# A change to a kernel

A Trainium2 kernel in Tile. Each change is traced through the code before it is run; then its result is given, and at the end why.

## The reference

~~~python
import jax, jax.numpy as jnp
from jax import lax
import numpy as np
D_MODEL = 1024
BATCH = 1
SEQ = 1024
DEPTH = 1
D_MIX = D_MODEL
D_CONV = D_MIX // 2
CONV_GROUPS = 8
CONV_GROUP_DIM = D_CONV // CONV_GROUPS
CONV_WIDTH = 3
GDN_HEADS = 4
GDN_HEAD_DIM = (D_MIX - D_CONV) // GDN_HEADS
GDN_WIDTH = GDN_HEADS * GDN_HEAD_DIM
GDN_CONV_WIDTH = 4
GDN_CHUNK = 64
D_FF = 2816
NORM_EPS = 1e-6
D_IN_PROJ = 3 * D_CONV + 4 * GDN_WIDTH + 2 * GDN_HEADS
kernel_name = 'hybrid_conv_gdn_macaron'
def rmsnorm(x, w, eps=NORM_EPS):
    xf = x.astype(jnp.float32)
    y = xf * lax.rsqrt(jnp.mean(xf * xf, axis=-1, keepdims=True) + eps)
    return (y * w.astype(jnp.float32)).astype(x.dtype)
def l2norm(x, eps=NORM_EPS):
    return x * lax.rsqrt(jnp.sum(x * x, axis=-1, keepdims=True) + eps)
def swiglu_ffn(x, w_in, w_out):
    gate, up = jnp.split(x @ w_in, 2, axis=-1)
    return (jax.nn.silu(gate) * up) @ w_out
def causal_depthwise_conv(x, w):
    K, C = w.shape
    return lax.conv_general_dilated(
        x, w[:, None, :].astype(x.dtype), window_strides=(1,), padding=[(K - 1, 0)],
        dimension_numbers=('NWC', 'WIO', 'NWC'), feature_group_count=C)
def short_conv_mixer(b_gate, c_gate, h, conv_w, out_gain):
    y = b_gate * causal_depthwise_conv(c_gate * h, conv_w)
    bsz, t, _ = y.shape
    y = rmsnorm(y.reshape(bsz, t, CONV_GROUPS, CONV_GROUP_DIM),
                out_gain.reshape(CONV_GROUPS, CONV_GROUP_DIM))
    return y.reshape(bsz, t, D_CONV)
def gated_delta_rule_chunked(q, k, v, g, beta):
    bsz, t, nh, dk = q.shape
    dv = v.shape[-1]
    c = GDN_CHUNK
    n = t // c
    q = q * (dk ** -0.5)
    to_chunks = lambda a: a.reshape(bsz, n, c, nh, a.shape[-1]).transpose(0, 3, 1, 2, 4)
    q, k, v = to_chunks(q), to_chunks(k), to_chunks(v)
    beta = beta.reshape(bsz, n, c, nh).transpose(0, 3, 1, 2)
    g = jnp.cumsum(g.reshape(bsz, n, c, nh).transpose(0, 3, 1, 2), axis=-1)
    k_beta = k * beta[..., None]
    v_beta = v * beta[..., None]
    causal = jnp.tril(jnp.ones((c, c), dtype=bool))
    strict = jnp.tril(jnp.ones((c, c), dtype=bool), -1)
    gdiff = g[..., :, None] - g[..., None, :]
    decay = jnp.exp(jnp.where(causal, gdiff, -jnp.inf))
    lower = jnp.where(strict, jnp.einsum('bhncd,bhnsd->bhncs', k_beta, k) * decay, 0.0)
    rhs = jnp.concatenate([v_beta, k_beta * jnp.exp(g)[..., None]], axis=-1)
    sol = lax.linalg.triangular_solve(lower, rhs, left_side=True, lower=True, unit_diagonal=True)
    u, w = sol[..., :dv], sol[..., dv:]
    attn_intra = jnp.where(causal, jnp.einsum('bhncd,bhnsd->bhncs', q, k) * decay, 0.0)
    q_dec = q * jnp.exp(g)[..., None]
    k_dec = k * jnp.exp(g[..., -1:] - g)[..., None]
    g_last = jnp.exp(g[..., -1])
    xs = tuple(jnp.moveaxis(a, 2, 0) for a in (q_dec, k_dec, u, w, attn_intra, g_last))
    def step(state, inp):
        q_c, k_c, u_c, w_c, a_c, gl = inp
        v_new = u_c - jnp.einsum('bhck,bhkv->bhcv', w_c, state)
        o_c = jnp.einsum('bhck,bhkv->bhcv', q_c, state) + jnp.einsum('bhcs,bhsv->bhcv', a_c, v_new)
        state = state * gl[..., None, None] + jnp.einsum('bhck,bhcv->bhkv', k_c, v_new)
        return state, o_c
    s0 = jnp.zeros((bsz, nh, dk, dv), jnp.float32)
    _, o = lax.scan(step, s0, xs)
    return o.transpose(1, 0, 3, 2, 4).reshape(bsz, t, nh, dv)
def gated_deltanet_mixer(q, k, v, z, b, a, conv_w, A_log, dt_bias, norm_w):
    bsz, t, _ = q.shape
    qkv = jax.nn.silu(causal_depthwise_conv(jnp.concatenate([q, k, v], axis=-1), conv_w))
    q, k, v = jnp.split(qkv.astype(jnp.float32), 3, axis=-1)
    heads = lambda a_: a_.reshape(bsz, t, GDN_HEADS, GDN_HEAD_DIM)
    q, k, v = l2norm(heads(q)), l2norm(heads(k)), heads(v)
    beta = jax.nn.sigmoid(b.astype(jnp.float32))
    g = -jnp.exp(A_log.astype(jnp.float32)) * jax.nn.softplus(a.astype(jnp.float32) + dt_bias.astype(jnp.float32))
    o = gated_delta_rule_chunked(q, k, v, g, beta)
    o = rmsnorm(o, norm_w) * jax.nn.silu(heads(z).astype(jnp.float32))
    return o.reshape(bsz, t, GDN_WIDTH).astype(z.dtype)
def setup_inputs(seed: int = 0) -> dict:
    key = jax.random.key(seed)
    ks = jax.random.split(key, 20)
    nrm = lambda k_, shape, fan_in: jax.random.normal(k_, shape, jnp.float32) * (fan_in ** -0.5)
    gain = lambda k_, shape: 1.0 + 0.05 * jax.random.normal(k_, shape, jnp.float32)
    L = DEPTH
    return {
        'x': jax.random.normal(ks[0], (BATCH, SEQ, D_MODEL), jnp.float32),
        'ffn1_norm': gain(ks[1], (L, D_MODEL)),
        'ffn1_w_in': nrm(ks[2], (L, D_MODEL, 2 * D_FF), D_MODEL),
        'ffn1_w_out': nrm(ks[3], (L, D_FF, D_MODEL), D_FF),
        'mix_norm': gain(ks[4], (L, D_MODEL)),
        'w_mix_in': nrm(ks[5], (L, D_MODEL, D_IN_PROJ), D_MODEL),
        'conv_short_w': nrm(ks[6], (L, CONV_WIDTH, D_CONV), CONV_WIDTH),
        'conv_out_norm': gain(ks[7], (L, D_CONV)),
        'gdn_conv_w': nrm(ks[8], (L, GDN_CONV_WIDTH, 3 * GDN_WIDTH), GDN_CONV_WIDTH),
        'gdn_A_log': jnp.log(jax.random.uniform(ks[9], (L, GDN_HEADS), jnp.float32, 1.0, 16.0)),
        'gdn_dt_bias': 1.0 + 0.1 * jax.random.normal(ks[10], (L, GDN_HEADS), jnp.float32),
        'gdn_out_norm': gain(ks[11], (L, GDN_HEAD_DIM)),
        'w_mix_out': nrm(ks[12], (L, D_MIX, D_MODEL), D_MIX),
        'ffn2_norm': gain(ks[13], (L, D_MODEL)),
        'ffn2_w_in': nrm(ks[14], (L, D_MODEL, 2 * D_FF), D_MODEL),
        'ffn2_w_out': nrm(ks[15], (L, D_FF, D_MODEL), D_FF),
        'final_norm': gain(ks[16], (D_MODEL,)),
    }
def reference(x, ffn1_norm, ffn1_w_in, ffn1_w_out, mix_norm, w_mix_in, conv_short_w, conv_out_norm,
              gdn_conv_w, gdn_A_log, gdn_dt_bias, gdn_out_norm, w_mix_out, ffn2_norm, ffn2_w_in,
              ffn2_w_out, final_norm):
    sizes = [D_CONV, D_CONV, D_CONV, GDN_WIDTH, GDN_WIDTH, GDN_WIDTH, GDN_WIDTH, GDN_HEADS, GDN_HEADS]
    splits = np.cumsum(sizes)[:-1].tolist()
    h = x
    for layer in range(DEPTH):
        h = h + 0.5 * swiglu_ffn(rmsnorm(h, ffn1_norm[layer]), ffn1_w_in[layer], ffn1_w_out[layer])
        u = rmsnorm(h, mix_norm[layer]) @ w_mix_in[layer]
        cb, cc, ch, gq, gk, gv, gz, gb, ga = jnp.split(u, splits, axis=-1)
        y_conv = short_conv_mixer(cb, cc, ch, conv_short_w[layer], conv_out_norm[layer])
        y_gdn = gated_deltanet_mixer(gq, gk, gv, gz, gb, ga, gdn_conv_w[layer], gdn_A_log[layer],
                                     gdn_dt_bias[layer], gdn_out_norm[layer])
        h = h + jnp.concatenate([y_conv, y_gdn], axis=-1) @ w_mix_out[layer]
        h = h + 0.5 * swiglu_ffn(rmsnorm(h, ffn2_norm[layer]), ffn2_w_in[layer], ffn2_w_out[layer])
    return rmsnorm(h, final_norm)
_drawn_inputs = setup_inputs
def setup_inputs(seed=0):
    import zlib
    import numpy as np
    out = dict(_drawn_inputs(seed))
    spreads = {}
    factors = {'gdn_A_log': 3.363, 'gdn_dt_bias': 8.0, 'gdn_out_norm': 3.82, 'ffn2_norm': 3.404}
    for name, (base, spread) in spreads.items():
        noise = np.random.default_rng([zlib.crc32(name.encode()), seed]).standard_normal(out[name].shape)
        drawn = base * np.exp(spread * noise) if base else spread * noise
        out[name] = __import__('jax').numpy.asarray(drawn.astype(out[name].dtype))
    for name, factor in factors.items():
        out[name] = (out[name] * factor).astype(out[name].dtype)
    return out
~~~

## The kernel

This version passes the check below. Parts that the changes do not touch are left out, as marked.

~~~python
from contextlib import ExitStack
import concourse.bass as bass
import concourse.tile as tile
from concourse import mybir
from concourse._compat import with_exitstack
F32 = mybir.dt.float32
F32R = mybir.dt.float32r
AF = mybir.ActivationFunctionType
ALU = mybir.AluOpType
P = 128
D = 1024
T = 1024
KT = D // P
KH = KT // 2
HALF = 512
NH = T // HALF
FF = 2816
NJ = FF // P
NK = NJ // 2
HEADS = 4
C = 128
NCH = T // C
CPH = NCH // NH
EPS = 1e-6
SLOTS = 56
RAWS = 8
WBUFS = 7
TEMPS = 16
# ... lines 29 to 35 stand in the diff
C_PN = C_IND + 2
C_PP = C_PN + 8
NCONST = C_PP + 8
V_N = {"ffn1": 0, "mix": 8, "ffn2": 16, "final": 24}
V_CS = 32
V_CO = V_CS + 12
V_GC = V_CO + 4
V_AL = V_GC + 48
V_DT = V_AL + 4
V_GN = V_DT + 4
NVEC = V_GN + 1
@with_exitstack
def tile_hybrid(
    ctx: ExitStack,
    tc: tile.TileContext,
    xT: bass.AP,
    xtok: bass.AP,
    w1_in: bass.AP,
    w1_out: bass.AP,
    w_qkv: bass.AP,
    w_ba: bass.AP,
    w_z: bass.AP,
    w_cv: bass.AP,
    w_mo: bass.AP,
    w2_in: bass.AP,
    w2_out: bass.AP,
    cst: bass.AP,
    eye: bass.AP,
    vec: bass.AP,
    out: bass.AP,
):
    nc = tc.nc
    PS = bass.MemoryType.PSUM
    const = ctx.enter_context(tc.tile_pool(name="const", bufs=1))
    dram = ctx.enter_context(tc.tile_pool(name="dram", bufs=1, space=bass.MemoryType.DRAM))
# ... lines 71 to 92 left out
    tasks, done_to = [], [0, 0, 0]
    def task(run=None, prep=None, load=None):
        tasks.append((load, prep, run))
    def run_tasks(to=None, between=None):
        to = len(tasks) if to is None else to
        while done_to[2] < to:
            stage = 2
            if done_to[1] < min(done_to[2] + AHEAD_PREP + 1, len(tasks)):
                stage = 0 if done_to[0] < min(done_to[1] + AHEAD_LOAD - AHEAD_PREP + 1, len(tasks)) else 1
            f = tasks[done_to[stage]][stage]
            done_to[stage] += 1
            if f is not None:
                f()
            if stage < 2:
                continue
            if between is not None:
                between()
# ... lines 110 to 140 left out
    def later(n, f):
        queue.append((count[0] + n, f))
    def tick():
        count[0] += 1
        due = [f for n, f in queue if n <= count[0]]
        queue[:] = [e for e in queue if e[0] > count[0]]
        for f in due:
            f()
    def mm3(ps, whi, wlo, xhi, xlo, start, stop):
# ... lines 150 to 152 left out
        tick()
# ... lines 154 to 157 left out
    class Norm:
        def __init__(self, hh, bank="ps"):
            self.hh, self.acc, self.rb, self.bank, self.waiting = hh, None, None, bank, []
# ... lines 161 to 167 left out
        def factor(self, total):
            ms = const.tile([P, 4], F32, name="ms", tag="ms", bufs=2)
            nc.vector.tensor_scalar(out=ms, in0=total, scalar1=1.0 / D, scalar2=EPS, op0=ALU.mult, op1=ALU.add)
            self.rs = const.tile([P, 4], F32, name="rs", tag="rs", bufs=4)
            nc.gpsimd.tensor_tensor(out=self.rs, in0=ms, in1=pneg[:, 0:4], op=ALU.pow)
# ... lines 173 to 188 left out
        def spread(self, pinned=True):
            self.rb = psum(self.bank)
            for b in range(4):
                ins = nc.tensor.matmul(out=self.rb[:, b * P:(b + 1) * P],
                                       lhsT=self.rs[:, b:b + 1].broadcast_to([P, P]),
# ... lines 194 to 197 left out
        def after(self, n, m):
            later(n, self.reduce)
            later(n + m, self.spread)
        def then(self, f):
            if self.rb is None:
                self.waiting.append(f)
            else:
                f()
    class Blocks:
# ... lines 207 to 212 left out
        def norm1(self, rb, d):
            hd_ = self.h[0][d]
            nc.vector.scalar_tensor_tensor(out=hd_, in0=hd_, scalar=self.gain(d), in1=rb,
                                           op0=ALU.mult, op1=ALU.mult)
        def split1(self, d):
            self.b["A11" if d < KH else "A12"][d % KH] = split(self.h[0][d], slot)
        def begin2(self, k):
            h2 = self.h[1]
            tc.keep_in_program_order(
                nc.scalar.activation(out=h2[k], in_=h2[k], func=AF.Copy, scale=self.gain(k)))
            nc.vector.scalar_tensor_tensor(out=h2[k], in0=h2[k + KH], scalar=self.gain(k + KH), in1=h2[k],
                                           op0=ALU.mult, op1=ALU.add)
        def sums(self, part, rb):
            h, b = self.h, self.b
            if part == 0:
                for k in range(KH):
                    s1, s2 = h[1][k], h[0][k]
                    nc.vector.tensor_tensor(out=s1, in0=s1, in1=rb, op=ALU.mult)
                    nc.vector.tensor_tensor(out=s2, in0=s2, in1=s1, op=ALU.subtract)
                    b["S1"][k] = split(s1, slot)
                    b["nS2"][k] = split(s2, slot)
            if part == 1:
                for k in range(KH):
                    a22, s2 = h[1][k + KH], h[0][k]
                    nc.vector.scalar_tensor_tensor(out=a22, in0=a22, scalar=self.gain(k + KH), in1=rb,
                                                   op0=ALU.mult, op1=ALU.mult)
                    s4 = temp(F32, "s4")
                    self.s4.append(s4)
                    pool_tt(s4, h[0][k + KH], s2, ALU.add)
                    nc.vector.tensor_tensor(out=s2, in0=s2, in1=a22, op=ALU.add)
                    b["S3"][k] = split(s2, slot)
            if part == 2:
                for k in range(KH):
                    b["A22"][k] = split(h[1][k + KH], slot)
                for k in range(KH):
                    b["S4"][k] = split(self.s4[k], slot)
    class Pair:
        def __init__(self, x, srcs, first, done):
            self.x, self.srcs, self.first, self.done = x, srcs, first, done
# ... lines 252 to 271 left out
        def run_p2(self):
            prod(self.x_ps, self.w.pop("B21"), self.x.b["A12"], False)
            self.done("C11", self.first(self.x_ps))
# ... lines 275 to 300 left out
                self.u2 = temp4(F32, "u2")
                nc.vector.tensor_tensor(out=inner(self.u2), in0=self.y, in1=inner(self.p1), op=ALU.add)
            def run_p5():
                self.z = psum()
                prod(self.z, self.w.pop("T1"), self.x.b["S1"], True)
            def run_p7():
                prod(self.y, self.w.pop("T3"), self.x.b["S3"], False)
                c = temp4(F32, "c22")
                nc.vector.tensor_tensor(out=inner(c), in0=self.y, in1=inner(self.p1), op=ALU.add)
                nc.vector.tensor_tensor(out=inner(c), in0=self.z, in1=inner(c), op=ALU.add)
                self.done("C22", c)
            def run_p4():
                prod(self.y, self.w.pop("T4"), self.x.b["A22"], False)
                nc.vector.tensor_tensor(out=inner(self.p1), in0=self.y, in1=inner(self.p1), op=ALU.add)
                self.done("C21", self.p1)
            def run_p3():
                prod(self.z, self.w.pop("B22"), self.x.b["S4"], False)
                nc.vector.tensor_tensor(out=inner(self.u2), in0=self.z, in1=inner(self.u2), op=ALU.add)
                self.done("C12", self.u2)
            yield run_p6, prep_p6, lambda: self.get("B11", "B12", "B22")
            yield run_p5, lambda: self.ready("T1", t["T1"])
            yield run_p7, lambda: self.tsum("T3", r["B22"], r["B12"], ALU.subtract)
            yield run_p4, lambda: self.tsum("T4", r["B21"], t["T2"], ALU.add), lambda: self.get("B21")
            yield run_p3, lambda: self.ready("B22")
    def all_pairs(pairs, x, norm2, between={}):
        norm2.then(lambda: x.sums(0, norm2.rb))
        for a in (0, 2):
            products = list(zip(*(p.body() for p in pairs[a:a + 2])))
            if a == 0:
                for one, two in zip(*products[:2]):
                    task(None, one[1], one[2])
                    task(None, two[1])
                for k in range(KH):
# ... lines 334 to 345 stand in the diff
            body = list(pairs[i].body())
            if EARLY <= i + 1 < len(pairs):
                body[2:2] = [pairs[i + 1].head1()]
                body[4:4] = [pairs[i + 1].head2()]
            for t in body:
                task(*t)
    def gate_pair(x, w_in, j, gs, store):
        t = {}
        def first(ps):
            c = temp4(F32, "c11")
            nc.scalar.activation(out=c[:, 3:HALF + 3], in_=ps, func=AF.Silu)
            return c
        def done(n, tile_):
            t[n] = tile_[:, 3:HALF + 3]
            if n == "C21":
                nc.scalar.activation(out=t[n], in_=t[n], func=AF.Silu)
            other = {"C11": "C12", "C12": "C11", "C21": "C22", "C22": "C21"}[n]
            if other in t:
                hf = 0 if n in ("C11", "C12") else 1
                g = t["C12"] if hf == 0 else t["C22"]
                nc.vector.tensor_tensor(out=g, in0=g, in1=t["C21" if hf else "C11"], op=ALU.mult)
                gs[j, hf] = g
                store(j, hf)
        return Pair(x, (w_in[j, 0], w_in[j, 1]), first, done)
    G_BLOCKS = ("A11", "A12", "A22", "S1", "nS2", "S3", "S4")
    def ffn_in(x, norms, w_in, name, start=None):
        gs = {}
        g_dr = {n: [dram.tile([P, HALF], F32, name=f"{name}{n}{k}") for k in range(NK)] for n in G_BLOCKS}
        def put(n, k, g):
            nc.sync.dma_start(out=g_dr[n][k], in_=g)
        def store(j, hf):
            k = j // 2
            if hf == 0:
# ... lines 379 to 381 left out
            if j % 2 and (j, 0) in gs and (j, 1) in gs:
# ... lines 383 to 389 left out
                for i, args in enumerate((("S1", a21, a22, ALU.add), ("nS2", a11, None, ALU.subtract),
                                          ("S3", a11, a21, ALU.subtract), ("S4", a12, None, ALU.add))):
                    later(8 + 5 * i, lambda args=args: make(*args))
# ... lines 393 to 399 left out
    def early_heads(pairs):
        for p in pairs:
            task(*p.head1())
        for p in pairs:
            task(*p.head2())
    def ffn_out(acc, fill, g_dr, w_out, t1_done, t2_done, by_tile=False):
# ... lines 406 to 410 left out
        def step(banks, a, b, k, start, held=None):
# ... lines 412 to 432 left out
            def run():
                if start and k == 0:
                    banks[:] = [psum() for _ in range(KH)]
# ... lines 436 to 441 left out
            if held is None:
                task(run, ready, loads)
            else:
                held.append(one)
                task(None, ready, loads)
        def product(banks, a, b, start, *to, then=None, after=None, by_tile=False):
            held = []
            for k in range(NK):
                step(banks, a, b, k, start, held if by_tile and k >= NK - KH else None)
                if KH <= k < KT:
                    for tile_ in {"A11": ((0, k - KH),), "A12": ((1, k - KH),), "nS2": ((0, k), (1, k))}.get(a, ()):
                        task(lambda tile_=tile_: fill(*tile_))
            def add(ds=range(KH)):
                for d in ds:
# ... lines 456 to 459 left out
                    if then is not None:
                        then(d)
                if after is not None:
                    after()
            if not by_tile:
                task(add)
                return
            for d in range(KH):
                task(lambda d=d: [one(d, i == KH - 1) for i, one in enumerate(held)] and add([d]))
# ... lines 469 to 473 left out
        product(ba, "S1", "T1", False, "C12", "C22", after=t1_done)
        product(bb, "S3", "T3", True, "C21", "C22", then=lambda d: t2_done(d + KH))
        product(ba, "A22", "T4", True, "C21", then=t2_done, by_tile=by_tile)
    def scoped(stack, name, temps=0):
        scope["sb"] = stack.enter_context(tc.tile_pool(name=name, bufs=1))
        scope["ps"] = stack.enter_context(tc.tile_pool(name=name + "ps", bufs=1, space=PS))
        scope["temp"] = lambda dt, n: scope["sb"].tile([P, HALF + 4], dt, name=n, tag="t", bufs=temps)
    def residual(src):
        tiles = [[None] * KT for _ in range(NH)]
# ... lines 483 to 486 left out
    h = [[slot(F32, "h") for d in range(KT)] for hf in range(NH)]
    h_dr = [[dram.tile([P, HALF], F32, name=f"h_dr{hf}{d}") for d in range(KT)] for hf in range(NH)]
    with ExitStack() as stack:
# ... lines 490 to 502 left out
        def first_heads(pairs):
# ... lines 504 to 511 left out
            get_x(0, *range(KH, KT))
# ... lines 513 to 517 left out
            def first(k):
                x.norm1(norms[0].rb, k)
                x.split1(k)
# ... lines 521 to 528 left out
            for k in range(KH):
                first(k)
            rows2 = []
            def then():
                for d in range(KH, KT):
                    first(d)
                norms[1].by_tokens(rows2)
# ... lines 536 to 538 left out
            for k in range(KH):
                task(lambda k=k: run(k))
            task(*early[4].head1())
            task(*early[0].head2())
            task(None, then, lambda: rows2.extend(by_tokens(1)))
            task(*early[1].head2())
            task(None, None, lambda: get_x(1, 0, 4, 1, 5))
            task(*early[2].head2())
            task(norms[1].spread, then2, lambda: get_x(1, 2, 6, 3, 7))
            task(*early[3].head2())
            task(*early[4].head2())
        g_dr = ffn_in(x, norms, w1_in, "f1", first_heads)
        acc, fill = residual([[xT[hf, d] for d in range(KT)] for hf in range(NH)])
        xm = Blocks(acc, "mix")
        nm = [Norm(acc[hf]) for hf in range(NH)]
        def t1_done():
            for d in range(KT):
                nm[0].square(d)
                nc.sync.dma_start(out=h_dr[0][d], in_=acc[0][d])
            nm[0].after(14, 4)
            def go():
                for d in range(KT):
                    xm.norm1(nm[0].rb, d)
                    xm.split1(d)
            nm[0].then(go)
# ... lines 564 to 569 left out
        task(lambda: nm[1].after(8, 4))
        rb2 = const.tile([P, HALF], F32, name="rb2")
        nm[1].then(lambda: nc.scalar.copy(out=rb2, in_=nm[1].rb))
        wba = const.tile([P, 12, 8], F32, name="wba")
        nc.sync.dma_start(out=wba[:, 0:KT, :], in_=w_ba)
        nc.vector.tensor_tensor(out=wba[:, KT:12, :], in0=wba[:, KH:KT, :], in1=wba[:, 0:KH, :], op=ALU.subtract)
# ... lines 576 to 579 left out
        def project_ba(hf):
            pb = psum()
            parts = ([(0, "A11"), (KH, "A12")], [(0, "S1"), (KT, "A22")])[hf]
# ... lines 583 to 587 left out
            later(10, lambda: finish_ba(hf, bas))
# ... lines 589 to 606 left out
        def gates():
            nc.scalar.activation(out=ch(beta), in_=ba[:, :, 0:4], func=AF.Exp, scale=-1.0)
# ... lines 609 to 625 left out
            poly = small("poly")
            nc.vector.tensor_scalar(out=poly, in0=s2, scalar1=1.0 / 15, scalar2=1.0 / 13, op0=ALU.mult, op1=ALU.add)
            for n in (11, 9, 7, 5, 3, 1):
                nc.vector.tensor_tensor(out=poly, in0=poly, in1=s2, op=ALU.mult)
                nc.vector.tensor_scalar(out=poly, in0=poly, scalar1=1.0 / n, scalar2=None, op0=ALU.add)
            nc.vector.tensor_tensor(out=poly, in0=poly, in1=ut, op=ALU.mult)
            nc.vector.tensor_scalar(out=ya, in0=ya, scalar1=0.0, scalar2=None, op0=ALU.max)
            nc.vector.scalar_tensor_tensor(out=gcol, in0=poly, scalar=2.0, in1=ya, op0=ALU.mult, op1=ALU.add)
            nc.vector.tensor_scalar(out=gcol, in0=gcol, scalar1=-1.0, scalar2=None, op0=ALU.mult)
            nc.vector.tensor_tensor(out=ch(gcol), in0=ch(gcol),
                                    in1=ealog.unsqueeze(1).broadcast_to([P, NCH, HEADS]), op=ALU.mult)
        qkv_dr = [[dram.tile([P, HEADS, HALF], F32, name=f"qkv_dr{g}{hf}") for hf in range(NH)] for g in range(3)]
        v_dr = [dram.tile([P, HALF + 3], F32, name=f"v_dr{n}") for n in range(HEADS)]
        u_dr = [dram.tile([P, HALF + 3], F32, name=f"u_dr{n}") for n in range(12)]
        def conv4(n, hf, u, acc):
            wc = V_GC + 4 * n
            nc.scalar.activation(out=acc, in_=u[:, 3:HALF + 3], func=AF.Copy, scale=vcol(wc + 3))
            for i in range(3):
                nc.vector.scalar_tensor_tensor(out=acc, in0=u[:, i:i + HALF], scalar=vcol(wc + i), in1=acc,
                                               op0=ALU.mult, op1=ALU.add)
            nc.scalar.activation(out=acc, in_=acc, func=AF.Silu)
            nc.sync.dma_start(out=qkv_dr[n // HEADS][hf][:, n % HEADS, :], in_=acc)
        def qkv_pair(n):
            us = {}
            def first(ps):
                u = temp4(F32, "u")
                nc.scalar.copy(out=u[:, 3:HALF + 3], in_=ps)
                return u
            def done(name, tile_):
                us[name] = tile_
                i = int(name[2]) - 1
                t1, t2 = (us.get(f"C{hf}{i + 1}") for hf in (1, 2))
                if t1 is not None and t2 is not None:
# ... lines 659 to 665 stand in the diff
            return Pair(xm, (w_qkv[n], w_qkv[n + 1]), first, done)
        pairs = [qkv_pair(n) for n in (4, 6, 0, 2, 8, 10)]
        early_heads(pairs[:EARLY])
        all_pairs(pairs, xm, nm[1], {0: lambda: project_ba(0), 2: lambda: project_ba(1)})
        order = [w_z[t] for t in range(HEADS)] + [w_cv[i * 4 + t] for t in range(4) for i in (1, 2, 0)]
        loaded, ahead = [], []
        def load_unit():
            if order:
                src = order.pop(0)
                loaded.append([load(src[:, i * HALF:(i + 1) * HALF]) for i in range(2)])
        def get_unit():
            if loaded:
                ahead.append([wsplit(r) for r in loaded.pop(0)])
        n_qkv = len(tasks)
        task(None, get_unit, load_unit)
        task(None, None, load_unit)
        run_tasks(n_qkv)
    z_dr = [dram.tile([P, HEADS, HALF], F32, name=f"z_dr{hf}") for hf in range(NH)]
    y_dr = [[[dram.tile([P, 2, HALF], F32, name=f"y_dr{part}{hf}{pr}") for pr in range(2)]
             for hf in range(NH)] for part in range(2)]
    with ExitStack() as stack:
        scoped(stack, "mx")
        mx = scope["sb"]
        def halo(dt, name):
            return mx.tile([P, HALF + 4], dt, name=name, tag="halo", bufs=3)
        scope["temp"] = halo
        a21 = []
        for k in range(KH):
            r = tt_tile("h21")
            nc.sync.dma_start(out=r, in_=h_dr[1][k])
            nc.vector.scalar_tensor_tensor(out=r, in0=r, scalar=xm.gain(k), in1=rb2, op0=ALU.mult, op1=ALU.mult)
            a21.append(split(r, slot))
        xs_all = [xm.b["A11"] + xm.b["A12"], a21 + xm.b["A22"]]
        gd_tiles = [slot(F32, "gd") for _ in range(22)]
        ring, used = {"r0": [slot(F32R, "r0") for _ in range(2)]}, {}
# ... lines 701 to 751 left out
        def compact(a):
            return lambda t, r, *_: a[rows(r), t * BLK:(t + 1) * BLK]
# ... lines 754 to 761 left out
        def build(c):
# ... lines 763 to 767 left out
            for part in (ghi, glo):
                r = gt_tile("r0")
                nc.gpsimd.tensor_tensor(out=heads(r), in0=over_heads(le), in1=along(cols(part, c).bitcast(F32)),
# ... lines 771 to 923 left out
        def scan(c):
# ... lines 925 to 957 left out
            while not z_done:
                next(rest)
            nc.sync.dma_start(out=heads(zt), in_=z_dr[hf][:, :, ts])
            ot = gt_tile("ot", 1)
            oss = col("oss")
            for t in range(HEADS):
                junk = mx.tile([P, P], F32, name="junk", tag="junk", bufs=1)
                nc.scalar.activation(out=junk, in_=po[:, t * P:(t + 1) * P], func=AF.Square,
                                     accum_out=oss[:, t:t + 1])
            nc.vector.tensor_tensor(out=oss, in0=oss, in1=qn2, op=ALU.mult)
            nc.vector.tensor_scalar(out=oss, in0=oss, scalar1=EPS, scalar2=None, op0=ALU.add)
            fac = col("fac")
            nc.gpsimd.tensor_tensor(out=fac, in0=oss, in1=pneg[:, 0:HEADS], op=ALU.pow)
            nc.vector.tensor_tensor(out=fac, in0=fac, in1=qn, op=ALU.mult)
            for t in range(HEADS):
                sl = slice(t * P, (t + 1) * P)
                nc.scalar.activation(out=ot[:, sl], in_=po[:, sl], func=AF.Copy, scale=fac[:, t:t + 1])
            yield
            yield
            pyt = flip(ot)
            yt = zt
            nc.vector.scalar_tensor_tensor(out=yt, in0=pyt, scalar=vcol(V_GN), in1=zt, op0=ALU.mult, op1=ALU.mult)
            for pr_ in range(2):
                nc.sync.dma_start(out=y_dr[1][hf][pr_][:, :, ts], in_=heads(yt)[:, 2 * pr_:2 * pr_ + 2, :])
            yield
        def conv_norm(acc, t, hf):
            sq = mx.tile([P, HALF], F32, name="sq", tag="cs", bufs=3)
            nc.scalar.activation(out=sq, in_=acc, func=AF.Square)
            def reduce():
                pc2 = psum("mm")
                for b in range(4):
                    nc.tensor.matmul(out=pc2[:, 2 * b:2 * b + 2], lhsT=sq[:, b * P:(b + 1) * P], rhs=ind2,
                                     start=True, stop=True)
                ms = mx.tile([P, 8], F32, name="cms", tag="cms", bufs=2)
                nc.vector.tensor_scalar(out=ms, in0=pc2[:, 0:8], scalar1=1.0 / 64, scalar2=EPS,
# ... lines 993 to 999 stand in the diff
                rb = psum("mm")
                for b in range(4):
                    nc.tensor.matmul(out=rb[:, b * P:(b + 1) * P], lhsT=rw[:, b * P:(b + 1) * P],
                                     rhs=ident, start=True, stop=True)
                nc.vector.scalar_tensor_tensor(out=acc, in0=acc, scalar=vcol(V_CO + t), in1=rb,
                                               op0=ALU.mult, op1=ALU.mult)
                nc.sync.dma_start(out=y_dr[0][hf][t // 2][:, t % 2, :], in_=acc)
            later(7, reduce)
        z_done = []
        def unit_steps(evac):
            w = ahead.pop(0)
            load_unit()
            get_unit()
            for hf in range(NH):
                ps = psum("mm")
                for k in range(KT):
                    wk, ks = w[k // KH], slice(k % KH * P, (k % KH + 1) * P)
                    mm3(ps, wk[0][:, ks], wk[1][:, ks], *xs_all[hf][k], k == 0, k == KT - 1)
                    if k < KT - 1:
                        yield
                evac(hf, ps)
                yield
        def z_steps():
            for t in range(HEADS):
                def evac(hf, ps):
                    s = mx.tile([P, HALF], F32, name="s", tag="cs", bufs=3)
                    nc.scalar.activation(out=s, in_=ps, func=AF.Silu)
                    nc.sync.dma_start(out=z_dr[hf][:, t, :], in_=s)
                yield from unit_steps(evac)
            z_done.append(True)
        def conv_steps():
            for t in range(4):
                ccs, us, accs = [], [], []
                def evac_c(hf, ps):
                    cc = mx.tile([P, HALF], F32, name="cc", tag="cs", bufs=3)
                    nc.scalar.copy(out=cc, in_=ps)
                    ccs.append(cc)
                def evac_h(hf, ps):
                    u = halo(F32, "u")
                    if hf == 0:
                        nc.vector.memset(u[:, 0:2], 0.0)
                    else:
                        nc.vector.tensor_copy(out=u[:, 0:2], in_=us[0][:, HALF:HALF + 2])
                    nc.vector.tensor_tensor(out=u[:, 2:HALF + 2], in0=ps, in1=ccs[hf], op=ALU.mult)
                    us.append(u)
                    wc = V_CS + 3 * t
                    acc = mx.tile([P, HALF], F32, name="acc", tag="acc", bufs=3)
                    nc.scalar.activation(out=acc, in_=u[:, 2:HALF + 2], func=AF.Copy, scale=vcol(wc + 2))
                    for i in range(2):
                        nc.vector.scalar_tensor_tensor(out=acc, in0=u[:, i:i + HALF], scalar=vcol(wc + i), in1=acc,
                                                       op0=ALU.mult, op1=ALU.add)
                    accs.append(acc)
                def evac_b(hf, ps):
                    nc.vector.tensor_tensor(out=accs[hf], in0=ps, in1=accs[hf], op=ALU.mult)
                    conv_norm(accs[hf], t, hf)
                for evac in (evac_c, evac_h, evac_b):
                    yield from unit_steps(evac)
        def others():
# ... lines 1058 to 1064 stand in the diff
                yield
                conv4(n, hf, u, mx.tile([P, HALF], F32, name="cv", tag="acc", bufs=3))
                yield
        late = late_convs()
        rest = others()
        owed = [0.0]
        def pump(n):
            owed[0] += n
            while owed[0] >= 1:
                owed[0] -= 1
                if next(rest, rest) is rest:
                    tick()
        def pipeline(gens, lag):
            gens, live = list(gens), []
            while gens or live:
                if gens and (not live or live[-1][1] >= lag):
                    live.append([gens.pop(0), 0])
                for e in list(live):
                    if next(e[0], live) is live:
                        live.remove(e)
                    else:
                        e[1] += 1
                        yield
        scanned = set()
        def inverse_and_scan(c):
            if c == CPH:
                for _ in side:
                    pass
            yield from finish(c)
            yield from scan(c)
            scanned.add(c)
        def drive(main, n_main, side, n_side):
            for _ in main:
                pump(n_main)
                for _ in range(n_side):
                    next(side, None)
        def second_half():
            for _ in pipeline([build(c) for c in (6, 7)], 6):
                pump(PACE[1])
                yield
            solving = solve(1)
            for _ in solving:
                next(solving, None)
# ... lines 1108 to 1117 stand in the diff
        side = solve(0)
        drive(pipeline([build(c) for c in (4, 5)], 3), PACE[0], side, 3)
        for _ in side:
            pass
        rings(qT=2, kT=1, vT=1, v=1, dec=1, kd=1, lt=1, eb=1, kg=2, qg=2, vs=2, kds=2, at=2, lts=1, zt=1, ot=1)
        side = second_half()
        scans = pipeline([inverse_and_scan(c) for c in range(NCH)], 5)
        while CPH - 1 not in scanned:
# ... lines 1126 to 1138 stand in the diff
                if u == 0:
                    ys[:] = [load(y_dr[part][hf][k // 2][:, k % 2, :]) for k in range(4)]
                w[u] = [load(w_mo[part, u][:, i * HALF:(i + 1) * HALF]) for i in range(2)]
            def ready(u):
# ... lines 1143 to 1149 stand in the diff
            def run(u, dd):
                d = 2 * u + dd
                ps = psum(bank)
                for k in range(4):
                    wk, sl = w[u][k // 2], slice((k % 2 * 2 + dd) * P, (k % 2 * 2 + dd + 1) * P)
# ... lines 1155 to 1161 stand in the diff
                        x2.begin2(d - KH)
            for u in range(4):
# ... lines 1164 to 1186 stand in the diff
        run_tasks(n_mix)
    with ExitStack() as stack:
        scoped(stack, "f2", TEMPS)
        acc, fill = residual(h2_dr)
        last = [Norm(acc[hf]) for hf in range(NH)]
        def pre_scaled(d):
            return d % 3 == 1
        def gain(hf, d):
            a = acc[hf][d]
            nc.scalar.activation(out=a, in_=a, func=AF.Copy, scale=vcol(V_N["final"] + d))
        def scale_out(hf, cut=slice(0, HALF)):
            rb = temp(F32, "rbs")
            nc.scalar.copy(out=rb[:, cut], in_=last[hf].rb[:, cut])
            for d in range(KT):
                a = acc[hf][d][:, cut]
                if pre_scaled(d):
                    nc.gpsimd.tensor_tensor(out=a, in0=a, in1=rb[:, cut], op=ALU.mult)
                else:
                    nc.vector.scalar_tensor_tensor(out=a, in0=a, scalar=vcol(V_N["final"] + d),
                                                   in1=last[hf].rb[:, cut], op0=ALU.mult, op1=ALU.mult)
                (nc.scalar if hf and pre_scaled(d) else nc.sync).dma_start(out=out[hf, d][:, cut], in_=a)
        def out_t1():
            for d in range(KT):
                last[0].square(d)
            last[0].after(14, 4)
            last[0].then(lambda: [gain(0, d) for d in range(KT) if pre_scaled(d)] and scale_out(0))
        def out_t2(d):
            last[1].square(d, nc.vector)
            if pre_scaled(d):
                gain(1, d)
        ffn_out(acc, fill, g_dr, w2_out, out_t1, out_t2, by_tile=True)
        run_tasks()
        sums = psum()
        ms, rs = (const.tile([P, 4], F32, name=n) for n in ("last_ms", "last_rs"))
        for i in range(2):
            two = slice(2 * i, 2 * i + 2)
            for b in range(2 * i, 2 * i + 2):
                nc.tensor.matmul(out=sums[:, b:b + 1], lhsT=last[1].acc[:, b * P:(b + 1) * P], rhs=ones[:, 0:1],
                                 start=True, stop=True)
            nc.vector.tensor_scalar(out=ms[:, two], in0=sums[:, two], scalar1=1.0 / D, scalar2=EPS,
                                    op0=ALU.mult, op1=ALU.add)
            nc.gpsimd.tensor_tensor(out=rs[:, two], in0=ms[:, two], in1=pneg[:, two], op=ALU.pow)
        rbs = [psum() for _ in range(2)]
        for i in range(2):
            for b in range(2 * i, 2 * i + 2):
                nc.tensor.matmul(out=rbs[i][:, b * P:(b + 1) * P], lhsT=rs[:, b:b + 1].broadcast_to([P, P]),
                                 rhs=ident, start=True, stop=True)
            last[1].rb = rbs[i]
            scale_out(1, slice(2 * i * P, (2 * i + 2) * P))
        while queue:
            tick()
# ... lines 1238 to 1244 left out
def kernel(**inputs):
# ... lines 1246 to 1252 left out
    def w_in(w):
        w = w.reshape(KT, P, 2, NJ, P).transpose(3, 2, 1, 0, 4)
        return w.reshape(NJ, 2, P, KT * P)
    def col_tiles(w):
        n = w.shape[1] // P
        return w.reshape(KT, P, n, P).transpose(2, 1, 0, 3).reshape(n, P, KT * P)
# ... lines 1259 to 1266 left out
    arrays = {
        "xT": a["x"][0].T.reshape(KT, P, NH, HALF).transpose(2, 0, 1, 3),
# ... lines 1269 to 1272 left out
        "w_ba": wm[:, 3584:3592].reshape(KT, P, 8).transpose(1, 0, 2),
# ... lines 1274 to 1286 left out
    out = nc.dram_tensor("out_0_dram", (NH, KT, P, HALF), F32, kind="ExternalOutput").ap()
# ... lines 1288 to 1292 left out
~~~

## The check

Each version is built for the chip and then run in the instruction-level simulator with its race detector on. The run must end, and the outputs must be finite and agree with the reference within bounds. A version can fail by a data race, a semaphore race, a deadlock, NaN or inf, wrong values, a read of memory that it has not written, or a refusal by the build. The simulator fills memory that was never written with NaN and refuses most reads of bytes that still belong to an earlier tile. Tile gives a tile its slot at its first write; tiles of one tag take their slots in the order in which the code first writes them, while other ready work may be reordered; a deadlock over slots is found when the kernel is built. The race detector takes semaphore waits and drains, with what follows from them, as order. Queue order serves between TensorE's matmuls and transposes, except in the row-tile case below; on another engine it does not order a compute instruction's write after an earlier compute instruction's read, whatever the distance. It also counts as data races, when nothing orders them, two engines on one PSUM bank and 32-partition quadrant, reads included; two matmuls from different row tiles of one tiling mode into one bank and quadrant; and two Pool instructions in which different Q7 cores both read or both write the same 16 partitions, the cores being counted from each operand's start partition. A wait on an engine's compute instruction covers its earlier compute instructions. Most reads of SBUF or PSUM bytes last written under another tensor's name are refused, padding included.

## Change 1, to the kernel above

~~~diff
--- before.py
+++ after.py
@@ -29,7 +29,7 @@
 AHEAD_PREP, AHEAD_LOAD = 4, 9
 BLK = 32
 NB = C // BLK
-PACE = (2.8, 2.2)
+PACE = (2.7, 2.05)
 EARLY = 5
 C_ID, C_LE, C_GT, C_ONE = 0, 128, 256, 384
 C_IND = 512
@@ -334,12 +334,11 @@
                     task(lambda k=k: [p.both(k) for p in pairs[:2]])
             for n, two in enumerate(products):
                 if a == 0 and n == 1:
-                    task(None, lambda: norm2.then(lambda: x.sums(1, norm2.rb)))
+                    task(lambda: norm2.then(lambda: x.sums(2, norm2.rb)),
+                         lambda: norm2.then(lambda: x.sums(1, norm2.rb)))
                 if a > 0 or n > 1:
                     for t in two:
                         task(*t)
-                if a == 0 and n == 2:
-                    task(None, lambda: norm2.then(lambda: x.sums(2, norm2.rb)))
             if a in between:
                 task(between[a])
         for i in range(4, len(pairs)):
@@ -659,7 +658,7 @@
                     nc.scalar.copy(out=t2[:, 0:3], in_=t1[:, HALF:HALF + 3])
                     nc.sync.dma_start(out=u_dr[n + i], in_=t2[:, 0:HALF + 3])
                     nc.gpsimd.memset(t1[:, 0:3], 0.0)
-                    if n < 2 * HEADS:
+                    if n < 2 * HEADS + 2:
                         conv4(n + i, 0, t1, temp(F32, "cv"))
                     else:
                         nc.sync.dma_start(out=v_dr[n + i - 2 * HEADS], in_=t1[:, 0:HALF + 3])
@@ -993,7 +992,7 @@
                                         op0=ALU.mult, op1=ALU.add)
                 rs = mx.tile([P, 8], F32, name="crs", tag="crs", bufs=2)
                 nc.gpsimd.tensor_tensor(out=rs, in0=ms, in1=pneg[:, 0:8], op=ALU.pow)
-                later(6, lambda: scale(rs))
+                later(8, lambda: scale(rs))
             def scale(rs):
                 rw = mx.tile([P, HALF], F32, name="rw", tag="cs", bufs=3)
                 nc.scalar.copy(out=rw.rearrange("p (e i) -> p e i", i=64), in_=along(rs, 64))
@@ -1058,7 +1057,7 @@
             yield from z_steps()
             yield from conv_steps()
         def late_convs():
-            first = [(n, 0, v_dr[n - 8]) for n in (8, 9, 10, 11)]
+            first = [(n, 0, v_dr[n - 8]) for n in (10, 11)]
             for n, hf, src in first + [(n, 1, u_dr[n]) for n in (4, 5, 6, 7, 0, 1, 2, 3, 8, 9, 10, 11)]:
                 u = halo(F32, "u")
                 nc.sync.dma_start(out=u[:, 0:HALF + 3], in_=src)
@@ -1108,10 +1107,6 @@
                 yield
         rings(qT=3, kT=3, vT=3, v=2, dec=3, kd=2, lt=2, eb=2)
         builds = pipeline([build(c) for c in range(CPH)], 3)
-        for _ in range(6):
-            next(builds)
-            pump(PACE[0])
-            next(late), next(late)
         drive(builds, PACE[0], late, 1)
         for _ in late:
             pass
@@ -1126,13 +1121,11 @@
             next(scans)
             pump(PACE[1])
             next(side, None)
-        for _ in rest:
-            pass
         h2 = [[None] * KT for _ in range(NH)]
         h2_dr = [[dram.tile([P, HALF], F32, name=f"h2_dr{hf}{d}") for d in range(KT)] for hf in range(NH)]
         x2 = Blocks(h2, "ffn2")
         norms2 = [Norm(h2[0], "mm"), Norm(h2[1])]
-        def mix_out(part, hf, also=None):
+        def mix_out(part, hf, last, also=None):
             bank = "mm"
             ys, w = [], {}
             def loads(u):
@@ -1143,7 +1136,7 @@
                 if u == 0:
                     ys[:] = [split(y, slot) for y in ys]
                 w[u] = [wsplit(r) for r in w[u]]
-                if part == 0:
+                if not last:
                     for d in (2 * u, 2 * u + 1):
                         h2[hf][d] = slot(F32, "h2")
                         tc.keep_in_program_order(nc.scalar.dma_start(out=h2[hf][d], in_=h_dr[hf][d]))
@@ -1155,7 +1148,7 @@
                     mm3(ps, wk[0][:, sl], wk[1][:, sl], *ys[k], k == 0, k == 3)
                 hn = h2[hf][d]
                 nc.vector.tensor_tensor(out=hn, in0=ps, in1=hn, op=ALU.add)
-                if part == 1:
+                if last:
                     norms2[hf].square(d, nc.vector if hf else None)
                     nc.sync.dma_start(out=h2_dr[hf][d], in_=hn)
                     if hf == 1 and d >= KH:
@@ -1164,23 +1157,23 @@
                 task(lambda u=u: run(u, 0), lambda u=u: ready(u), lambda u=u: loads(u))
                 task(lambda u=u: run(u, 1), also and (lambda u=u: also(u)))
         run_tasks()
-        for n in range(6):
-            tick()
-            next(scans)
-        mix_out(0, 0)
-        mix_out(1, 0)
-        task(lambda: norms2[0].after(8, 4))
-        norms2[0].then(lambda: [x2.norm1(norms2[0].rb, d) for d in range(KT)])
-        mix_out(0, 1)
         def between():
             for _ in range(2):
                 next(scans, None)
+        n_first = len(tasks)
+        task(lambda: print('LEFT', len([None for _ in rest])))
+        mix_out(1, 0, False)
+        run_tasks(n_first + 5, between)
+        mix_out(0, 0, True)
+        task(lambda: norms2[0].after(8, 4))
+        norms2[0].then(lambda: [x2.norm1(norms2[0].rb, d) for d in range(KT)])
+        mix_out(0, 1, False)
         run_tasks(len(tasks), between)
         for _ in scans:
             pass
         while queue:
             tick()
-        mix_out(1, 1, lambda u: [x2.split1(d) for d in (2 * u, 2 * u + 1)])
+        mix_out(1, 1, True, lambda u: [x2.split1(d) for d in (2 * u, 2 * u + 1)])
         n_mix = len(tasks)
         task(lambda: norms2[1].after(8, 4))
         g_dr = ffn_in(x2, norms2, w2_in, "f2")
~~~

### Trace

1. Hunks in order:
- `PACE` goes from (2.8, 2.2) to (2.7, 2.05): fewer `rest` steps are traced per build or scan step.
- `all_pairs`: `sums(2)` becomes the run stage of the task whose prep is `sums(1)`. It touches blocks A22 and S4, and the `s4` temps.
- `done` in `qkv_pair`: n = 8, 9 now use `conv4` with a temp, not `v_dr`.
- `conv_norm`: `scale` comes 8 ticks after `reduce`, not 6. It touches tags `cs`, `crs`, `acc` and bank `mm`.
- `late_convs`: the first list is (10, 11).
- The loop of six build steps with two `next(late)` each is gone.
- The early drain of `rest` is gone. `mix_out` gets `last`, and the order for half 0 becomes part 1, then part 0. The drain becomes a task with a print. The six ticks with `next(scans)` are gone.

2. `sums(2)`. Does a reader of A22 or S4 come first? The task sits at n == 1, before the tasks of n > 1. `run_p7` reads S3 and `run_p4` reads A22, followed by `run_p3` on S4, all later. If `rb` is still None, `then` appends to `waiting`, and part 1 (a prep, run earlier) is appended before part 2. `sums(2)` reads no `rb`, so the PSUM bank is not held longer. With the task at index b, the old prep stood at about b+3 and was traced just before run b-1, since `AHEAD_PREP` is 4. The new one is traced at run b. The four `s4` temps live about one task longer; the count of live temps cannot be formed from the printed lines. No order fault appears.

3. V tiles. For n = 8, `n < 2 * HEADS + 2` is 8 < 10, true for i = 0 and 1, so `conv4` writes `qkv_dr[2][0][:, 0]` and `[:, 1]`. For n = 10 the test fails and `v_dr[2]`, `v_dr[3]` are written. `late_convs` reads `v_dr[n - 8]` for 10 and 11, which are 2 and 3. Its second list reads `u_dr[8..11]`, which every pair still writes. `conv4` reads columns 0 to 514 of `t1`: 0:3 come from the memset and 3:515 from the evacuation. No row is missed or unwritten.

4. Late pace. Does a build read V of half 0 before its convolution is traced? Each item takes two `next` calls: one loads, one convolves. Before: four items, eight calls, two per build step, complete after build step 4. Now: two items, four calls, one per step in `drive`, again complete after build step 4, and item 10 after step 2. The build's loads are left out, but the last of these writes falls at the same build step. The remaining 12 items are finished by `for _ in late` before builds 4 and 5. Closed.

5. Halo tiles (bufs=3). `late_convs` has one tile between its load and its convolution; `conv_steps` holds `us[0]` and `us[1]`. That is three live. Each older tile has its last reader traced before a fourth is needed.

6. `later(8)`. Put `evac_b` of half 0 at tick X. Then `reduce` is at X+7 and `scale` at X+15. Half 1 evacuates at X+8, reduces at X+15 and scales at X+23. At X+15 the queue holds half 0's `scale` (appended X+7) before half 1's `reduce` (appended X+8). The `cs` order is sq0, sq1, rw0 (X+15), cc0 (X+16), rw1 (X+23), cc1 (X+24). sq0 was last read at X+7, sq1 at X+15 and rw0 at X+15. At X+24 only cc0 and cc1 are live, so three buffers serve. `crs` holds two at most. The next `acc` comes at about X+32, after both scales. Closed.

7. Does `mix_out(0, 0, True)` load `y_dr[0][0]` before its last writer is traced? The drain ends at X+8 at the earliest. `run_tasks(n_first + 5, between)` runs the drain task and four mix runs of four `mm3` calls each: 16 ticks, so X+24. Half 0's `scale` was due at X+15 and half 1's at X+23. The tasks of `mix_out(0, 0, True)` are appended only after that call, so lookahead cannot reach them. Both writers are traced before the loads, and Tile orders the DRAM reads after them.

8. Does `mix_out(1, 0, False)` load early? Its loads are traced before the drain, from `y_dr[1][0]`. Those bytes are written by scans 0 to 3, and `while CPH - 1 not in scanned` has ended, so scan 3 has yielded its last store. `y_dr[1][1]` is read only after `for _ in scans`. Closed.

9. `last`. For half 0, part 1 allocates `h2` and loads `h_dr`; part 0 adds, squares, and stores `h2_dr`. For half 1, part 0 allocates and part 1 finishes. Each `h2` tile is written before its add, and `norms2[0].after` follows the second part. The sum changes order only in rounding. The later list `last` is in another scope.

10. Lookahead against the drain is the hard place. Before the drain runs, preps up to n_first+4 are traced: four y splits, `wsplit` for u = 0, 1, and four `h2` slots. Loads reach n_first+8: 4 y and 8 w raws. The slots: `xs_all` has 16 blocks of hi and lo, 32; `gd_tiles` 22; `r0` 2: 56 = `SLOTS`. But the nine of `gd_tiles` that only `build` uses and the two of `r0` have had their last access, so the four y splits can go; the fourth `h2` slot waits until the drain's matmuls release `xs_all`. Are those matmuls held by anything queued ahead of them? They read weights already split. A blocked write does not stop other ready work that no fixed order, such as `keep_in_program_order`, holds behind it.

11. Raws, with `RAWS = 8`. The y loads take 4 until their splits, and w for u = 2, 3 take 4 (their prep comes after the drain). If the drain called `load_unit` with `order` non-empty, its raws would compete with these. Such a call happens only if unit 13 of 16 has not started, that is with at least 48 of 256 steps left. The new paces cut the pumped steps by about 4 to 7 percent, some 10 to 18 steps. How many the passing pace left is not printed, since build and scan step counts are left out. A remainder over 48 looks unlikely.

12. Weight buffers, `WBUFS = 7`. Mix holds 4 pairs, and the current and ahead units hold up to 4. The eighth waits for the current unit, whose matmuls are ready; then 3 buffers serve units of 2. No cycle.

13. ACT order. `keep_in_program_order` on the `h2` DMAs may hold later ACT work until a slot frees. If only the last unit is left, its PSUM is evacuated by `nc.vector.tensor_tensor` and its `acc` was made earlier. The final matmuls need no new ACT result, so `xs_all` is released and the DMAs go. With unit 14 also left, `acc` comes from ACT, but unit 15's two PSUM tiles can still be filled if its weights are already split (`get_unit` does that when unit 14 starts) and `mm` has two banks; that number is left out. The helper's exact meaning is not printed.

14. Removed six ticks. They flushed `scale` before the old loads; step 7's 16 ticks replace them. The final `while queue: tick()` remains. Slots later: at most 22 + 16 `h2` + 16 for two sets of y + 1 `nacc` = 55, under 56, as the old order needed.

15. Weighing. No certain fault was met. The riskiest new access is the load of `y_dr[0][0]`, closed by `run_tasks(n_first + 5, between)` with its 16 ticks. The residual risk is a slot deadlock from tracing mix preps before the drain, possible only with a long remainder or a strict ACT order. The print drains `rest` fully and leaves the arithmetic real. The forecast is a pass, with deadlock as the alternative.

Verdict before the run: it passes the check (chance of passing: 73 in 100).

### Result

The version passed the check.

## Why change 1 passed

A near version produced NaN or inf:

~~~text
NonfiniteError: y_dr001_7254 has 65536 nan elements, 100%
~~~

From that version to this one:

~~~diff
--- before.py
+++ after.py
@@ -30,5 +30,5 @@
 BLK = 32
 NB = C // BLK
-PACE = (2.7, 2.1)
+PACE = (2.7, 2.05)
 EARLY = 5
 C_ID, C_LE, C_GT, C_ONE = 0, 128, 256, 384
@@ -1122,13 +1122,9 @@
             pump(PACE[1])
             next(side, None)
-        LEFT=[0]
-        for _ in rest:
-            LEFT[0]+=1
-        print('LEFT',LEFT)
         h2 = [[None] * KT for _ in range(NH)]
         h2_dr = [[dram.tile([P, HALF], F32, name=f"h2_dr{hf}{d}") for d in range(KT)] for hf in range(NH)]
         x2 = Blocks(h2, "ffn2")
         norms2 = [Norm(h2[0], "mm"), Norm(h2[1])]
-        def mix_out(part, hf, also=None):
+        def mix_out(part, hf, last, also=None):
             bank = "mm"
             ys, w = [], {}
@@ -1141,5 +1137,5 @@
                     ys[:] = [split(y, slot) for y in ys]
                 w[u] = [wsplit(r) for r in w[u]]
-                if part == 0:
+                if not last:
                     for d in (2 * u, 2 * u + 1):
                         h2[hf][d] = slot(F32, "h2")
@@ -1153,5 +1149,5 @@
                 hn = h2[hf][d]
                 nc.vector.tensor_tensor(out=hn, in0=ps, in1=hn, op=ALU.add)
-                if part == 1:
+                if last:
                     norms2[hf].square(d, nc.vector if hf else None)
                     nc.sync.dma_start(out=h2_dr[hf][d], in_=hn)
@@ -1162,15 +1158,15 @@
                 task(lambda u=u: run(u, 1), also and (lambda u=u: also(u)))
         run_tasks()
-        for n in range(6):
-            tick()
-            next(scans)
-        mix_out(0, 0)
-        mix_out(1, 0)
-        task(lambda: norms2[0].after(8, 4))
-        norms2[0].then(lambda: [x2.norm1(norms2[0].rb, d) for d in range(KT)])
-        mix_out(0, 1)
         def between():
             for _ in range(2):
                 next(scans, None)
+        n_first = len(tasks)
+        task(lambda: print('LEFT', len([None for _ in rest])))
+        mix_out(1, 0, False)
+        run_tasks(n_first + 5, between)
+        mix_out(0, 0, True)
+        task(lambda: norms2[0].after(8, 4))
+        norms2[0].then(lambda: [x2.norm1(norms2[0].rb, d) for d in range(KT)])
+        mix_out(0, 1, False)
         run_tasks(len(tasks), between)
         for _ in scans:
@@ -1178,5 +1174,5 @@
         while queue:
             tick()
-        mix_out(1, 1, lambda u: [x2.split1(d) for d in (2 * u, 2 * u + 1)])
+        mix_out(1, 1, True, lambda u: [x2.split1(d) for d in (2 * u, 2 * u + 1)])
         n_mix = len(tasks)
         task(lambda: norms2[1].after(8, 4))
~~~

The weakest place is the load of `y_dr[0][0]` in `mix_out(0, 0, True)`. A load traced before the store has no writer to wait for. In `conv_norm`, if the last half-0 `evac_b` falls at tick X, `reduce` comes at X+7 and, with `later(8, ...)`, `scale` and its store come at X+15.

The near version drains `rest` to X+8 if steps remain, adds six ticks (X+14), and then appends the tasks of `mix_out(0, 0)`, whose first loads `run_tasks` traces before any further `mm3` tick. That is one tick short. The message fits: `y_dr001` is part 0, half 0, `pr` 1, and 65536 = 128 × 512 is one loaded slice. Likely it is t = 3, stored by the last `scale`; the message names neither the load nor the store. The count assumes that the six `next(scans)` calls add no ticks; those lines are left out.

With the old `later(6, ...)`, the store fell at X+13, inside the six ticks.

The passing version appends `mix_out(0, 0, True)` only after `run_tasks(n_first + 5, between)`. That call runs the drain task and four part-1 runs of four `mm3` each, 16 ticks, to X+24. Half 0's store at X+15 and half 1's at X+23 are both traced first. The deciding rule is inferred from how Tile tracks dependencies, through the accesses traced so far: a load is ordered only after writers already traced. The message confirms the unwritten bytes.

On a chip. No chip run of this version is shown, and a pass in the simulator leaves that open.

The trace in hindsight. The forecast was right. Step 7 decided it: it found the load of `y_dr[0][0]` as the place to test and counted X+15 and X+23 against X+24, which recounts correctly. Step 6 gave the tick numbers it rests on, and step 14 named the six ticks as the old protection. The result settles the doubts of steps 10 to 13 for this build: no slot, raw or weight-buffer deadlock arose from tracing mix preps before the drain. Steps 11 and 13 rested on left-out build and scan step counts, the `mm` bank count and the unprinted meaning of `keep_in_program_order`; step 2 left the count of live temps open.

To carry over. When a deferred store's delay grows or flushing ticks are removed, count ticks from the last producer to the first traced load, lookahead included. Here six ticks sufficed for `later(6, ...)` and fell one short for `later(8, ...)`.
